# A change to a kernel

A Trainium2 kernel in raw Bass. Each change is traced through the code before it is run; then its result is given, and at the end why.

## The inputs

From the reference program:

~~~python
D_MODEL = 1024
BATCH = 1
SEQ = 256
DEPTH = 2
CTX_LEN = 256
GRID_W = 64
N_MOD = 9
NORM_EPS = 1e-6
D_FF = 2816
ATTN_HEADS = 8
ATTN_KV_HEADS = 2
ATTN_GROUP = ATTN_HEADS // ATTN_KV_HEADS
ATTN_HEAD_DIM = 128
WINDOW = 128
ATTN_BLOCK = 128
ROPE_THETA = 10000.0
GLA_HEADS = 4
GLA_KEY_DIM = 128
GLA_VALUE_DIM = 256
GLA_GATE_RANK = 16
GLA_GATE_TEMP = 16.0
GLA_CHUNK = 64
ATTN_Q_W = ATTN_HEADS * ATTN_HEAD_DIM
ATTN_KV_W = ATTN_KV_HEADS * ATTN_HEAD_DIM
GLA_K_W = GLA_HEADS * GLA_KEY_DIM
GLA_V_W = GLA_HEADS * GLA_VALUE_DIM
CTX_SIDE_COLS = (ATTN_KV_W, ATTN_KV_W, GLA_K_W, GLA_V_W, GLA_GATE_RANK, GLA_GATE_RANK)
QUERY_SIDE_COLS = (ATTN_Q_W, GLA_K_W, GLA_V_W, D_MODEL, D_MODEL)
N_CTX_SIDE = sum(CTX_SIDE_COLS)
IN_COLS = N_CTX_SIDE + sum(QUERY_SIDE_COLS)
kernel_name = 'hybrid_flow_backbone_block'
_drawn_inputs = setup_inputs
def setup_inputs(seed: int = 0) -> dict:
    key = jax.random.key(seed)
    ks = jax.random.split(key, 24)
    f32 = jnp.float32
    def nrm(k, shape, scale):
        return jax.random.normal(k, shape, f32) * scale
    return {
        'x': nrm(ks[0], (BATCH, SEQ, D_MODEL), 1.0),
        'c': nrm(ks[1], (BATCH, D_MODEL), 1.0),
        'ctx': nrm(ks[2], (BATCH, CTX_LEN, D_MODEL), 1.0),
        'c_ctx': nrm(ks[3], (D_MODEL,), 1.0),
        'w_mod': nrm(ks[4], (DEPTH, D_MODEL, N_MOD * D_MODEL), 0.5 * D_MODEL ** -0.5),
        'b_mod': nrm(ks[5], (DEPTH, N_MOD * D_MODEL), 0.02),
        'norm_w': 1.0 + nrm(ks[6], (DEPTH, 3, D_MODEL), 0.02),
        'ffn1_w13': nrm(ks[7], (DEPTH, D_MODEL, 2 * D_FF), D_MODEL ** -0.5),
        'ffn1_w2': nrm(ks[8], (DEPTH, D_FF, D_MODEL), D_FF ** -0.5),
        'ffn2_w13': nrm(ks[9], (DEPTH, D_MODEL, 2 * D_FF), D_MODEL ** -0.5),
        'ffn2_w2': nrm(ks[10], (DEPTH, D_FF, D_MODEL), D_FF ** -0.5),
        'w_in': nrm(ks[11], (DEPTH, D_MODEL, IN_COLS), D_MODEL ** -0.5),
        'q_norm_w': 1.0 + nrm(ks[12], (DEPTH, ATTN_HEAD_DIM), 0.02),
        'k_norm_w': 1.0 + nrm(ks[13], (DEPTH, ATTN_HEAD_DIM), 0.02),
        'attn_sink': nrm(ks[14], (DEPTH, ATTN_HEADS), 0.5),
        'gla_gate_w_fwd': nrm(ks[15], (DEPTH, GLA_GATE_RANK, GLA_K_W), GLA_GATE_RANK ** -0.5),
        'gla_gate_b_fwd': nrm(ks[16], (DEPTH, GLA_K_W), 0.1),
        'gla_gate_w_bwd': nrm(ks[17], (DEPTH, GLA_GATE_RANK, GLA_K_W), GLA_GATE_RANK ** -0.5),
        'gla_gate_b_bwd': nrm(ks[18], (DEPTH, GLA_K_W), 0.1),
        'gla_norm_w': 1.0 + nrm(ks[19], (DEPTH, GLA_VALUE_DIM), 0.02),
        'w_branch_attn': nrm(ks[20], (DEPTH, ATTN_Q_W, D_MODEL), ATTN_Q_W ** -0.5),
        'w_branch_gla': nrm(ks[21], (DEPTH, GLA_V_W, D_MODEL), GLA_V_W ** -0.5),
        'w_out': nrm(ks[22], (DEPTH, D_MODEL, D_MODEL), D_MODEL ** -0.5),
    }
def setup_inputs(seed=0):
    import zlib
    import numpy as np
    out = dict(_drawn_inputs(seed))
    spreads = {}
    factors = {'norm_w': 6.308,
     'q_norm_w': 8.0,
     'k_norm_w': 8.0,
     'attn_sink': 8.0,
     'gla_gate_w_fwd': 2.927,
     'gla_gate_b_fwd': 8.0,
     'gla_gate_w_bwd': 2.771,
     'gla_gate_b_bwd': 8.0,
     'gla_norm_w': 8.0}
    for name, (base, spread) in spreads.items():
        noise = np.random.default_rng([zlib.crc32(name.encode()), seed]).standard_normal(out[name].shape)
        drawn = base * np.exp(spread * noise) if base else spread * noise
        out[name] = jnp.asarray(drawn.astype(out[name].dtype))
    for name, factor in factors.items():
        out[name] = (out[name] * factor).astype(out[name].dtype)
    return out
~~~

## The kernel

This version passes the check below. Parts that the changes do not touch are left out, as marked.

~~~python
from contextlib import ExitStack
import numpy as np
import concourse.bass as bass
import concourse.mybir as mybir
F32 = mybir.dt.float32
F32R = mybir.dt.float32r
U8 = mybir.dt.uint8
ALU = mybir.AluOpType
ACT = mybir.ActivationFunctionType
AX = mybir.AxisListType
P = 128
D = 1024
LN_EXP = "natural_log_exp_and_others"
KT = D // P
S = 256
T2 = 2 * S
NTB = T2 // P
DEPTH = 2
N_MOD = 9
EPS = 1e-6
D_FF = 2816
# ... lines 22 to 31 left out
UW = 256
UN = KT * UW
# ... lines 34 to 62 left out
START = schedule()
# ... lines 64 to 80 left out
def hybrid_backbone(nc, a, out):
    ctx = ExitStack()
    with ctx:
        def sb(name, shape, dt=F32, stack=ctx):
            return stack.enter_context(nc.sbuf_tensor(name, shape, dt))
        def sem(name):
            return ctx.enter_context(nc.semaphore(name))
        PS = ctx.enter_context(nc.psum_tensor("PS", [P, 8, 512], F32))
        xT = sb("xT", [P, KT, T2])
        hH = sb("hH", [P, KT, T2], F32R)
        hL = sb("hL", [P, KT, T2], F32R)
        raw = sb("raw", [P, 2, UN])
        WH = sb("WH", [P, 2, UN], F32R)
        WL = sb("WL", [P, 2, UN], F32R)
# ... lines 95 to 102 left out
        ident = sb("ident", [P, P])
# ... lines 104 to 121 left out
        with ExitStack() as r:
            xin = sb("xin", [P, NTB, D], stack=r)
            rows = sb("rows", [P, 4, P], stack=r)
# ... lines 125 to 132 left out
        with ExitStack() as r:
# ... lines 134 to 148 left out
            with ExitStack() as r2:
# ... lines 150 to 155 left out
                with ExitStack() as r3:
                    lrT = sb("lrT", [P, T2], F32R, stack=r3)
                    gkq = sb("gkq", [P, 2, 2, T2], stack=r3)
                    gvn = sb("gvn", [P, NTB, DV], stack=r3)
# ... lines 160 to 165 left out
                    st = sb("st", [P, 6, DV], stack=r3)
                    dec = sb("dec", [P, 2, NTB], stack=r3)
        const_in = sem("const_in")
# ... lines 169 to 174 stand in the diff
        gw_zero = sem("gw_zero")
        gw_hi = sem("gw_hi")
        gw_lo = sem("gw_lo")
# ... lines 178 to 180 left out
        raw_in = [sem("raw_in0"), sem("raw_in1")]
        hi_ready = sem("hi_ready")
        lo_ready = sem("lo_ready")
        half_done = sem("half_done")
        y_done = sem("y_done")
        out_half = sem("out_half")
        vec_t = sem("vec_t")
        vec_ready = sem("vec_ready")
        cond_silu = sem("cond_silu")
# ... lines 190 to 202 left out
        x_t = sem("x_t")
        x_ready = sem("x_ready")
# ... lines 205 to 218 left out
        h_hi = sem("h_hi")
        h_ready = sem("h_ready")
# ... lines 221 to 223 left out
        gate_in = [sem("gate_in0"), sem("gate_in1")]
# ... lines 225 to 242 left out
        ident_in = sem("ident_in")
# ... lines 244 to 296 left out
        w13_d = [a[w][l].rearrange("(k p) c -> p k c", p=P) for l in range(DEPTH) for w in ("ffn1_w13", "ffn2_w13")]
# ... lines 298 to 301 left out
        def half(t, par, e, rows):
            if rows:
                return t[:, par, e * UN // 2:(e + 1) * UN // 2]
            return t[:, par, :].rearrange("p (k e c) -> p e k c", k=KT, e=2)[:, e]
# ... lines 306 to 343 left out
            return t[:, par, :].rearrange("p (k c) -> p k c", k=KT)[:, :, 2 * RANK * at:2 * RANK * (at + count)]
        def conditions(v):
            return range(1 if v >= X_ONLY else 2)
# ... lines 347 to 353 stand in the diff
        def norm_tokens(n):
            return T2 if n < 5 else S
        def halves(n):
            cs = range(norm_tokens(n) // S)
            return [(kt, c) for kt in range(FULL[n]) for c in cs] + [(kt, c) for c in cs for kt in range(FULL[n], KT)]
        def half_at(n, kt, c):
            return sum(len(halves(m)) for m in range(n)) + halves(n).index((kt, c)) + 1
        def adds_c(n):
            return (ADDED - 1) * (n - n // 3)
# ... lines 363 to 368 stand in the diff
            l, j = divmod(n, 3)
            u = START[("attn_proj", l)] if j == 1 else START[("ffn_in", 2 * l + j // 2)]
            return u, u + 1
        PAIR_OF = {START[("ffn_in", k)] + f: (f % 2, GROUPS * k + f // 2 + 1) for k in range(2 * DEPTH) for f in range(FT)}
# ... lines 373 to 382 stand in the diff
                dst = raw[:, n % 2, :].rearrange("p (k c) -> p k c", k=shape)
                sp.dma_start(dst, view).then_inc(raw_in[n % 2], 16)
            def load_pair(n, f, view):
                if n >= 2:
                    sp.wait_ge(lo_ready, 2 * n - 2)
                dst = raw[:, n % 2, :].rearrange("p (k e c) -> p e k c", k=KT, e=2)
                sp.dma_start(dst[:, 0], view[:, :, f * P:(f + 1) * P]).then_inc(raw_in[n % 2], 16)
                sp.dma_start(dst[:, 1], view[:, :, D_FF + f * P:D_FF + (f + 1) * P]).then_inc(gate_in[f % 2], 16)
            def load_first(kt, part):
                src = a["w_mod"][0][kt * P:(kt + 1) * P, 0:MW].rearrange("p (v e c) -> p e v c", v=2, e=2)[:, part]
                sp.dma_start(first_view(kt, part), src).then_inc(mfirst_in[part][kt], 16)
            def load_mod(p):
                (l, j), kt = divmod(FIRST_MODS + p // KT, N_MOD), p % KT
                if p == KT * (MODS_IN_FFN[1][0] - FIRST_MODS):
                    sp.wait_ge(br_done, 2 * KT)
                if p == KT * (LAST_MOD - FIRST_MODS):
                    sp.wait_ge(br_done, 4 * KT)
                if p < 2:
                    sp.wait_ge(mod_mm, p + 1)
# ... lines 402 to 413 stand in the diff
            for dst, name in ((swap, "c_swap"), (ropeC, "c_cos"), (ropeS, "c_sin"), (amask, "c_amask")):
                sp.dma_start(dst[:], a[name]).then_inc(const_in, 16)
            def load_gates(l):
                sp.wait_ge(gw_zero, l + 1)
                sp.dma_start(gw_raw[0:RANK, 0, :], a["gla_gate_w_fwd"][l]).then_inc(gw_in, 16)
                sp.dma_start(gw_raw[RANK:2 * RANK, 1, :], a["gla_gate_w_bwd"][l]).then_inc(gw_in, 16)
            for k in range(2 * DEPTH):
                l = k // 2
                if k % 2 == 1:
                    n = START[("attn_proj", l)]
                    cols = [COL["av"], COL["ak"]] + [COL["aq"] + j * UW for j in range(4)]
# ... lines 425 to 434 left out
                    sp.wait_ge(lo_ready, 2 * n - 2)
                    sp.dma_start(low_rank(raw, n % 2), win_d[l][:, :, COL["lr"]:COL["lr"] + 2 * RANK]).then_inc(raw_in[n % 2], 16)
# ... lines 437 to 459 left out
                for f in range(FT + 2):
# ... lines 461 to 465 left out
                    if k == 3 and f == 3:
                        sp.wait_ge(m_ready, DEPTH * KT)
# ... lines 468 to 474 left out
            for b in range(4):
                tok, own = b // 2, slice(b % 2 * 512, (b % 2 + 1) * 512)
                sp.wait_ge(out_ready, b + 1)
                sp.dma_start(out[0][tok * P:(tok + 1) * P, own], xout[:, tok, own]).then_inc(out_in_dram, 16)
            sp.wait_ge(out_in_dram, 16 * 4)
        @block.gpsimd
        def _(pool):
# ... lines 482 to 484 left out
            def diffs(l, q):
# ... lines 486 to 493 left out
                for v, m in enumerate(LEVELS):
# ... lines 495 to 506 left out
                    nc.gpsimd.tensor_tensor(ov[:, 1, :, 0, :], bv[:, 1, :, 0, :], bm, ALU.subtract).then_inc(lv_diff, 1)
# ... lines 508 to 514 left out
            for l in range(DEPTH):
# ... lines 516 to 518 left out
                nc.gpsimd.memset(gw_raw[:], 0.0).then_inc(gw_zero, 1)
                add_squares(3 * l + 1)
                for h in range(GH):
# ... lines 522 to 527 stand in the diff
            act.dma_start(rows[0:48, 3, :], a["norm_w"].rearrange("l j (r p) -> (l j r) p", p=P)).then_inc(rows_in, 16)
            for at, name in ((Q_NORM, "q_norm_w"), (K_NORM, "k_norm_w"), (BIAS_F, "gla_gate_b_fwd"),
                             (BIAS_B, "gla_gate_b_bwd"), (GLA_NORM, "gla_norm_w")):
                src = a[name].rearrange("l (r p) -> (l r) p", p=P)
                act.dma_start(rows[64 + at:64 + at + src.shape[0], 3, :], src).then_inc(rows_in, 16)
            def prep(n, rows=False, only=None):
                if n >= N_UNITS:
                    return
                act.wait_ge(raw_in[n % 2], (n // 2 + 1) * 16)
                if n >= 2:
                    act.wait_ge(half_done, 2 * n - 2)
                for e in range(2) if only is None else (only,):
                    if e and n in PAIR_OF:
# ... lines 541 to 547 stand in the diff
            act.wait_ge(eps_ready, 1)
            def square(n, kt, c=None):
                a0, a1 = (0, norm_tokens(n)) if c is None else (c * S, (c + 1) * S)
                act.wait_ge(x_ready, half_at(n, kt, a1 // S - 1))
                nc.scalar.activation(sq[:, kt, a0:a1], xT[:, kt, a0:a1], ACT.Square).then_inc(sq_done, (a1 - a0) // S)
            def norm(n):
                l, j = divmod(n, 3)
# ... lines 555 to 562 stand in the diff
                    if j != 2:
                        for kt in range(WAIT_C[n]):
                            square(n, kt, 1)
                def log(c):
                    own = slice(c * S, (c + 1) * S)
                    act.wait_ge(ss_done, 2 * n + c + 1)
                    nc.scalar.activation(rstd[:, own], PS[:, sum_bank(n, c), own], ACT.Ln, bias=epsc[:, 0:1], scale=1.0 / D).then_inc(ln_done, 1)
                def root(c):
                    own = slice(c * S, (c + 1) * S)
                    act.wait_ge(ln_done, 2 * n + c + 1)
                    nc.scalar.activation(rstd[:, own], rstd[:, own], ACT.Exp, scale=-0.5).then_inc(rstd_done, 1)
                def high(kt, c):
                    own = slice(c * S, (c + 1) * S)
                    shift = mod[:, (N_MOD * l + 3 * j) * KT + kt, c:c + 1]
                    if n == 0:
                        act.wait_ge(xn_done, first_at(kt, c))
                        nc.scalar.copy(hH[:, kt, own], sq[:, kt, own]).then_inc(h_hi, 1)
                        return
                    act.wait_ge(xn_done, norm_at(n, kt, c))
# ... lines 582 to 596 stand in the diff
                    return
                for kt in range(KT):
                    high(kt, 0)
                    if n and two and kt == 0:
                        square(n, WAIT_C[n], 1)
# ... lines 602 to 604 left out
                if n:
                    prep(second, only=0)
                    for kt in range(WAIT_C[n] + 1, KT):
                        square(n, kt, 1)
# ... lines 609 to 613 left out
            def ffn(k):
# ... lines 615 to 617 left out
                for i in range(GROUPS):
# ... lines 619 to 621 left out
                    act.wait_ge(half_done, 2 * (u + 1))
# ... lines 623 to 626 left out
                    if k == 3 and i in (1, 2):
                        act.wait_ge(out_t, i)
                        nc.scalar.copy(x_tok[i - 1], PS[:, 2 + 2 * i:4 + 2 * i, :].rearrange("p a (b c) -> p (a b) c", b=2)).then_inc(xtok_done, 1)
                    act.wait_ge(half_done, 2 * (u + 2))
                    nc.scalar.activation(sg[:, 1, 0:T], PS[:, 1, 0:T], ACT.Silu).then_inc(silu_done, 1)
                    act.wait_ge(gated_b, g + 1)
                    nc.scalar.copy(hidH[:, 2 * i:2 * i + 2, 0:T], sg[:, :, 0:T]).then_inc(hid_hi, 1)
# ... lines 634 to 638 left out
            def attn_proj(l):
                n = START[("attn_proj", l)]
                act.wait_ge(half_done, 2 * (n + 1))
                for b in (0, 2):
                    nc.scalar.copy(vH[:, b:b + 2, :], PS[:, 2 * b:2 * b + 2, 0:UW]).then_inc(v_hi, 1)
                def squares(j):
                    act.wait_ge(half_done, 2 * (n + j + 1))
# ... lines 646 to 658 left out
                def split(j):
                    for e, (t, T) in enumerate(qk_tiles(l, j)):
                        act.wait_ge(qk_rot, t + 1)
                        dst = kH[:, e, 0:T] if j == 1 else actH[:, 2 * (j - 2) + e, 0:T]
                        nc.scalar.copy(dst, qn[:, e, 0:T]).then_inc(qk_hi, 1)
# ... lines 664 to 684 left out
            def exps(l, i):
                A0, (kv, qb) = set0[l], SETS[l][i]
                k0, nkb = keys(qb)
# ... lines 688 to 695 left out
            def attention(l):
# ... lines 697 to 707 left out
                for i, (kv, qb) in enumerate(sets):
                    k0, nkb = keys(qb)
# ... lines 710 to 772 left out
            def gla_head(l, h, n):
# ... lines 774 to 847 left out
                act.wait_ge(half_done, 2 * (n + 4))
# ... lines 849 to 859 left out
            def gla(l):
# ... lines 861 to 863 left out
                for pr in range(2):
                    for z in range(2):
# ... lines 866 to 874 left out
                        act.wait_ge(half_done, 2 * (u + 1))
# ... lines 876 to 903 left out
        def _(dve):
            def prep(n, rows=False, only=None):
                if n >= N_UNITS:
                    return
                for e in range(2) if only is None else (only,):
# ... lines 909 to 923 stand in the diff
                if first and p:
                    dve.wait_ge(mod_turned, p // KT)
# ... lines 926 to 959 left out
            def first_scaled(c, k0, k1):
                own = slice(c * S, (c + 1) * S)
                dve.wait_ge(ss_done, c + 1)
                dve.wait_ge(rstd_done, c + 1)
                for kt in range(k0, k1):
                    nc.vector.tensor_tensor(sq[:, kt, own], xT[:, kt, own], rstd[:, own], ALU.mult).then_inc(xr_done, 1)
            def first_norm(c, part):
                own = slice(c * S, (c + 1) * S)
                dve.wait_ge(coef_ready, part + 1)
                dve.wait_ge(xr_done, FIRST_SCALED[part][c])
# ... lines 970 to 972 left out
                def low(kt):
                    dve.wait_ge(h_hi, first_at(kt, c))
# ... lines 975 to 983 stand in the diff
                if v > FIRST_MODS:
                    dve.wait_ge(mod_sum, v - FIRST_MODS)
# ... lines 986 to 991 left out
            def mod_columns(v):
                dve.wait_ge(mod_sum, v - 1)
                own = slice(KT * v, KT * (v + 1))
                for g in range(P // 32):
                    lanes = slice(32 * g, 32 * g + 32)
                    if v >= X_ONLY:
                        total = PS[lanes, 5, 0:32].rearrange("p (k g) -> p k g", g=4)[:, :, g].unsqueeze(2).to_broadcast([32, KT, 2])
                    else:
# ... lines 1000 to 1019 stand in the diff
                return mod[:, (N_MOD * l + j) * KT:(N_MOD * l + j + 1) * KT, :]
            def norm_coefs(n):
                l, j = divmod(n, 3)
# ... lines 1023 to 1025 left out
            def norm(n):
# ... lines 1027 to 1029 left out
                def scaled(kt, c):
                    own = slice(c * S, (c + 1) * S)
                    nc.vector.scalar_tensor_tensor(sq[:, kt, own], xT[:, kt, own], coefA[:, kt, c:c + 1], rstd[:, own],
                                                   ALU.mult, ALU.mult).then_inc(xn_done, 1)
                def low(kt, c):
                    own = slice(c * S, (c + 1) * S)
                    dve.wait_ge(h_hi, norm_at(n, kt, c))
                    nc.vector.scalar_tensor_tensor(hL[:, kt, own], sq[:, kt, own], shift[:, kt, c:c + 1],
                                                   hH[:, kt, own].bitcast(F32), ALU.add, ALU.subtract).then_inc(h_ready, 1)
# ... lines 1039 to 1065 left out
            def residual(n, kt, c):
                m = n - 1
                dve.wait_ge(coefg_ready, n)
                if m % 3 == 1:
                    u = START[("out", m // 3)]
                    if kt < FULL[n] or norm_tokens(n) == S:
                        dve.wait_ge(half_done, 2 * u + kt + 1)
                    elif (kt, c) == halves(n)[-1]:
                        dve.wait_ge(half_done, 2 * u + KT)
                    else:
                        dve.wait_ge(out_half, 2 * c + kt - FULL[n] + 1)
                else:
                    k = 2 * (m // 3) + m % 3 // 2
                    at = kt if kt < FULL[n] else kt + c * (KT - FULL[n])
                    if (kt, c) == halves(n)[-1]:
                        dve.wait_ge(half_done, 2 * START[("ffn_out", k)] + 2 * GROUPS)
                    else:
                        dve.wait_ge(y_done, (2 * KT - FULL[1] - 1) * k + at + 1)
                own = slice(c * S, (c + 1) * S)
                nc.vector.scalar_tensor_tensor(xT[:, kt, own], PS[:, kt, own], coefG[:, kt, c:c + 1], xT[:, kt, own],
                                               ALU.mult, ALU.add).then_inc(x_ready, 1)
# ... lines 1087 to 1095 left out
                n, steps, ends = START[("ffn_in", k)], mod_steps(k), mod_ends(k)
# ... lines 1097 to 1144 left out
            def attn_proj(l):
# ... lines 1146 to 1172 left out
                def low(j):
                    for e, (t, T) in enumerate(qk_tiles(l, j)):
                        dve.wait_ge(qk_hi, t + 1)
                        hi = kH[:, e, 0:T] if j == 1 else actH[:, 2 * (j - 2) + e, 0:T]
                        lo = kL[:, e, 0:T] if j == 1 else actL[:, 2 * (j - 2) + e, 0:T]
# ... lines 1178 to 1200 left out
            def maxima(l, i):
                A0, (kv, qb) = set0[l], SETS[l][i]
                k0, nkb = keys(qb)
# ... lines 1204 to 1219 left out
            def scale(l, i):
                A0, (kv, qb) = set0[l], SETS[l][i]
                k0, nkb = keys(qb)
# ... lines 1223 to 1232 left out
            def attention(l):
# ... lines 1234 to 1245 left out
                for i, (kv, qb) in enumerate(sets):
                    k0, nkb = keys(qb)
# ... lines 1248 to 1491 left out
        def _(pe):
            mm = nc.tensor.matmul
            def mm3(o, wh, wl, ah, al, start, stop, rest=False):
                mm(o, wh, ah, start=start, stop=False, skip_group_check=rest)
                mm(o, wh, al, start=False, stop=False, skip_group_check=rest)
                return mm(o, wl, ah, start=False, stop=stop, skip_group_check=rest)
            def weights(par):
                return (WH[:, par, :].rearrange("p (k c) -> p k c", k=KT), WL[:, par, :].rearrange("p (k c) -> p k c", k=KT))
            def unit_cols(n, bank, rh, rl, T, tiles=2, step=1, between=None):
                wh, wl = weights(n % 2)
                for m in range(tiles):
# ... lines 1503 to 1514 left out
                    ins.then_inc(half_done, 3 - tiles)
                    if between and m == 0 and tiles == 2:
                        between.pop(0)()
            def tile_cols(n, m, bank, rh, rl, T, k0=0, k1=KT):
                wh, wl = weights(n % 2)
                cols, o = slice(m * P, (m + 1) * P), PS[:, bank, 0:T]
                if k0 == 0:
                    pe.wait_ge(hi_ready, 2 * n + m + 1)
# ... lines 1523 to 1525 left out
                if k0 == 0:
                    pe.wait_ge(lo_ready, 2 * n + m + 1)
                for kt in range(k0, k1):
                    ins = mm(o, wl[:, kt, cols], rh[:, kt, 0:T], start=False, stop=kt == KT - 1)
                if k1 == KT:
                    ins.then_inc(half_done, 1)
            def cols_high(n, kt, c, bank, step=1):
                wh, wl = weights(n % 2)
# ... lines 1534 to 1538 left out
            def cols_low(n, kt, c, end, bank, step=1):
                wh, own = weights(n % 2)[0], slice(c * S, (c + 1) * S)
                for m in range(2):
                    ins = mm(PS[:, bank + m * step, own], wh[:, kt, m * P:(m + 1) * P], hL[:, kt, own], start=False, stop=kt == KT - 1)
                    if end:
                        ins.then_inc(half_done, 1)
            def rows_high(n, kt, c):
                wh, wl = weights(n % 2)
# ... lines 1547 to 1550 left out
            def rows_low(n, kt, c, end):
                wh = weights(n % 2)[0]
                for b in (2 * c, 2 * c + 1):
                    ins = mm(PS[:, (0, 1, 4, 5)[b], 0:UW], hL[:, kt, b * P:(b + 1) * P], wh[:, kt, :], start=False, stop=kt == KT - 1)
                if end:
                    ins.then_inc(half_done, 2)
            def first_two(norm, high, low, bank, way):
                n, cs = next_units(norm)[0], norm_tokens(norm) // S
                wh, wl = weights((n + 1) % 2)
                pe.wait_ge(lo_ready, 2 * n + 2)
                for c in range(cs):
                    own = slice(c * S, (c + 1) * S)
                    for kt in range(KT):
                        pe.wait_ge(h_hi, norm_at(norm, kt, c))
                        high(n, kt, c)
                        if kt:
                            pe.wait_ge(h_ready, norm_at(norm, kt - 1, c))
                            low(n, kt - 1, c, False)
                    pe.wait_ge(h_ready, norm_at(norm, KT - 1, c))
                    low(n, KT - 1, c, c == cs - 1)
                    for m in range(2):
                        cols, o = slice(m * P, (m + 1) * P), PS[:, bank + m * way, own]
                        pe.wait_ge(hi_ready, 2 * n + 2 + m + 1)
                        for kt in range(KT):
                            mm(o, wh[:, kt, cols], hH[:, kt, own], start=kt == 0, stop=False)
                            mm(o, wh[:, kt, cols], hL[:, kt, own], start=False, stop=False)
                        pe.wait_ge(lo_ready, 2 * n + 2 + m + 1)
                        for kt in range(KT):
                            ins = mm(o, wl[:, kt, cols], hH[:, kt, own], start=False, stop=kt == KT - 1)
                        if c == cs - 1:
# ... lines 1581 to 1643 stand in the diff
                for b in range(NTB):
                    o = PS[:, bank + b // 2, b % 2 * UW:b % 2 * UW + UW]
                    for kt in range(KT):
                        mm(o, hH[:, kt, b * P:(b + 1) * P], wh[:, kt, :], start=kt == 0, stop=False)
                        mm(o, hL[:, kt, b * P:(b + 1) * P], wh[:, kt, :], start=False, stop=False)
                    if b == 0:
                        pe.wait_ge(lo_ready, 2 * n + 2)
                    for kt in range(KT):
                        ins = mm(o, hH[:, kt, b * P:(b + 1) * P], wl[:, kt, :], start=False, stop=kt == KT - 1)
                    if between and b < NTB - 1:
                        between.pop(0)()
                ins.then_inc(half_done, 2)
# ... lines 1656 to 1666 left out
            def first_turn(part):
                if part == 0:
                    pe.wait_ge(first_row, 1)
                else:
                    pe.wait_ge(mod_row, 1)
                    pe.wait_ge(mod_done, 1)
                for q in (2 * part, 2 * part + 1):
                    ins = nc.tensor.transpose(PS[:, 5, q * P:(q + 1) * P], mrow[:, q * P:(q + 1) * P], ident[:])
                ins.then_inc(mod_t if part else first_t, 1)
# ... lines 1676 to 1684 left out
                for e in range(2):
                    ins = mm(PS[:, 4 + e, :], ones[:], mod_sums(0)[:, e * 512:(e + 1) * 512], start=True, stop=True)
                ins.then_inc(mod_sum, 1)
# ... lines 1688 to 1706 stand in the diff
                    pe.wait_ge(x_ready, half_at(n, sum_bank(n, c), norm_tokens(n) // S - 1))
                few = (KT - 2, KT - 1, 0) if c else (0, KT - 2, KT - 1)
                first, last = (0, KT - 1) if tiles else (few[0], few[-1])
                for kt in tiles or few:
                    if n and kt == 0 and c and FULL[n] == 0:
# ... lines 1712 to 1714 left out
                    else:
                        pe.wait_ge(sq_done, half_at(n, kt, c))
                    ins = mm(PS[:, sum_bank(n, c), own], ones[:], sq[:, kt, own], start=kt == first, stop=kt == last)
# ... lines 1718 to 1729 stand in the diff
                T, g0 = tokens(k), GROUPS * k
                n, ends = START[("ffn_in", k)], mod_ends(k)
                if k == 0:
# ... lines 1733 to 1744 left out
                def down(g, e, m, a0=0, a1=T):
                    f = 2 * g + e
                    wh = WH[:, (n + g) % 2, :].rearrange("p (k c) -> p k c", k=2)
                    wl = WL[:, (n + g) % 2, :].rearrange("p (k c) -> p k c", k=2)
                    return mm3(PS[:, m, a0:a1], wh[:, e, m * P:(m + 1) * P], wl[:, e, m * P:(m + 1) * P],
                               hidH[:, f, a0:a1], hidL[:, f, a0:a1], f == 0, f == FT - 1, a0 > 0)
                def down_rows(g, e, b):
                    f, tok, own = 2 * g + e, slice(b // 2 * P, (b // 2 + 1) * P), slice(b % 2 * 512, (b % 2 + 1) * 512)
                    wh = WH[:, (n + g) % 2, :].rearrange("p (k c) -> p k c", k=2)[:, e, own]
                    wl = WL[:, (n + g) % 2, :].rearrange("p (k c) -> p k c", k=2)[:, e, own]
# ... lines 1755 to 1757 left out
                if k == 3:
                    pe.wait_ge(mod_done, MODS)
                    for g in range(GROUPS - 1):
                        pe.wait_ge(hid_lo, g0 + g + 1)
                        for e in range(2):
                            pe.wait_ge(lo_ready, 2 * (n + g) + e + 1)
                            for b in range(4):
                                ins = down_rows(g, e, b)
                            ins.then_inc(half_done, 1)
                    g = GROUPS - 1
                    pe.wait_ge(hid_lo, g0 + g + 1)
                    pe.wait_ge(lo_ready, 2 * (n + g) + 2)
# ... lines 1770 to 1775 left out
                for e in range(2):
                    pe.wait_ge(lo_ready, 2 * n + e + 1)
# ... lines 1778 to 1791 left out
                ins.then_inc(half_done, 2)
# ... lines 1793 to 1820 left out
            def scores(l, i):
                A0, (kv, qb) = set0[l], SETS[l][i]
                k0, nkb = keys(qb)
# ... lines 1824 to 1872 left out
            def attention(l):
# ... lines 1874 to 1881 left out
                def values(i, blocks):
                    kv, qb = sets[i]
                    k0, nkb = keys(qb)
# ... lines 1885 to 1922 left out
            def rank_cols(l, k0, k1):
                n = START[("gla_proj", l)]
                both, wh = low_rank(WH, n % 2, 0, 2), low_rank(WH, n % 2)
# ... lines 1926 to 2066 left out
            def out_proj(l):
                T = qtokens(l)
                n = START[("out", l)]
                wh, wl = weights(n % 2)
# ... lines 2071 to 2105 left out
                wh, wl = weights(u % 2)
# ... lines 2107 to 2132 left out
def shape_constants():
    p = np.arange(P)
    tok = np.arange(S)
    half, quarter = P // 2, P // 4
# ... lines 2137 to 2161 left out
~~~

## The check

Each version is built for the chip and then run in the instruction-level simulator with its race detector on. The run must end, and the outputs must be finite and agree with the reference within bounds. A version can fail by a data race, a semaphore race, a deadlock, NaN or inf, wrong values, a read of memory that it has not written, or a refusal by the build. The simulator fills memory that was never written with NaN and refuses most reads of bytes that still belong to an earlier tile.

## Change 1, to the kernel above

~~~diff
--- before.py
+++ after.py
@@ -169,6 +169,11 @@
         ones_in = sem("ones_in")
         mfirst_in = [[sem(f"mfirst_in{e}{i}") for i in range(KT)] for e in range(2)]
         x_in = sem("x_in")
+        ctx_in = sem("ctx_in")
+        cond_in = sem("cond_in")
+        cond_t = sem("cond_t")
+        first_hi = sem("first_hi")
+        first_lo = sem("first_lo")
         rows_in = sem("rows_in")
         sink_in = sem("sink_in")
         gw_in = sem("gw_in")
@@ -347,7 +352,7 @@
         def mod_sums(c):
             return mraw[:, 1, c * D:(c + 1) * D]
         ADDED = 6
-        FULL = [KT, 0, 6, 0, 0, 0, 0]
+        FULL = [0, 0, 6, 0, 0, 0, 0]
         WAIT_C = [None, 4, 6, 4, 4, None]
         def sum_bank(n, c):
             return (6 if n == 0 else 4) if c else 0
@@ -363,6 +368,10 @@
         def norm_at(n, kt, c):
             return KT * (2 * n + c) + kt + 1
         HALF = KT // 2
+        def first_raw(u, e, kh):
+            return raw[:, e, :].rearrange("p (k f c) -> p f k c", k=KT, f=2)[:, u, kh * HALF:(kh + 1) * HALF]
+        def first_cols(t, u, e, kh):
+            return half(t, u, e, False)[:, kh * HALF:(kh + 1) * HALF]
         def first_at(kt, c):
             return KT * (kt // HALF) + HALF * c + kt % HALF + 1
         def next_units(n):
@@ -373,10 +382,8 @@
         block = ctx.enter_context(nc.Block())
         @block.sync
         def _(sp):
-            sp.dma_start(rows[0:16, 2, :], a["cond_rows"]).then_inc(rows_in, 16)
-            sp.dma_start(ident[:], a["c_ident"]).then_inc(ident_in, 16)
             sp.dma_start(xin[:, 0:2, :], a["x"][0].rearrange("(t p) d -> p t d", p=P)).then_inc(x_in, 16)
-            sp.dma_start(xin[:, 2:4, :], a["ctx"][0].rearrange("(t p) d -> p t d", p=P)).then_inc(x_in, 16)
+            sp.dma_start(xin[:, 2:4, :], a["ctx"][0].rearrange("(t p) d -> p t d", p=P)).then_inc(ctx_in, 16)
             def load(n, view, shape=KT):
                 if n >= 2:
                     sp.wait_ge(lo_ready, 2 * n - 2)
@@ -402,12 +409,16 @@
                 else:
                     sp.wait_ge(mod_acc, 2 * (p - 1))
                 sp.dma_start(mod_buf(p), a["w_mod"][l][kt * P:(kt + 1) * P, j * D:(j + 1) * D]).then_inc(mraw_in[p % 2], 16)
+            def load_first_weights(kh):
+                for e, landed in ((0, raw_in[kh]), (1, gate_in[kh])):
+                    dst = raw[:, e, :].rearrange("p (k c) -> p k c", k=KT)[:, kh * HALF:(kh + 1) * HALF]
+                    sp.dma_start(dst, w13_d[0][:, kh * HALF:(kh + 1) * HALF, e * D_FF:e * D_FF + UW]).then_inc(landed, 16)
             for kt in range(KT):
                 load_first(kt, 0)
-            for f in range(2):
-                load_pair(START[("ffn_in", 0)] + f, f, w13_d[0])
+            load_first_weights(0)
             for kt in range(KT):
                 load_first(kt, 1)
+            load_first_weights(1)
             sp.dma_start(lmask_f[:], a["c_lmask"]).then_inc(lmask_in, 16)
             sp.dma_start(fold[:], a["c_fold"]).then_inc(fold_in, 16)
             sp.dma_start(negsink[:], a["attn_sink"].rearrange("l h -> (l h)").partition_broadcast(P)).then_inc(sink_in, 16)
@@ -522,6 +533,8 @@
                     diffs(l, GH * l + h)
         @block.scalar
         def _(act):
+            act.dma_start(ident[:], a["c_ident"]).then_inc(ident_in, 16)
+            act.dma_start(rows[0:16, 2, :], a["cond_rows"]).then_inc(cond_in, 16)
             act.dma_start(ones[:], a["c_ones"]).then_inc(ones_in, 16)
             act.dma_start(rows[0:72, 0, :], a["b_mod"][0].rearrange("(r p) -> r p", p=P)).then_inc(rows_in, 16)
             act.dma_start(rows[0:72, 1, :], a["b_mod"][1].rearrange("(r p) -> r p", p=P)).then_inc(rows_in, 16)
@@ -541,7 +554,7 @@
                         f, count = PAIR_OF[n]
                         act.wait_ge(gate_in[f], 16 * count)
                     nc.scalar.copy(half(WH, n % 2, e, rows), half(raw, n % 2, e, rows)).then_inc(hi_ready, 1)
-            act.wait_ge(vec_t, 3)
+            act.wait_ge(cond_t, 1)
             act.wait_ge(cst_zero, 1)
             nc.scalar.activation(cst[:, :, 0:2].rearrange("p k c -> p c k"), PS[:, 7, 0:16].rearrange("p (c k) -> p c k", c=2),
                                  ACT.Silu).then_inc(cond_silu, 1)
@@ -555,8 +568,9 @@
                 second, two = next_units(n)[1], norm_tokens(n) == T2
                 nc.scalar.preload_act_table_set(LN_EXP)
                 if n == 0:
-                    for kt in range(KT):
-                        square(n, kt)
+                    for c in range(2):
+                        for kt in range(KT):
+                            square(n, kt, c)
                 else:
                     for kt in range(KT - 2 if j == 2 else 0, KT):
                         square(n, kt, 0)
@@ -582,15 +596,23 @@
                     nc.scalar.activation(hH[:, kt, own], sq[:, kt, own], ACT.Identity, bias=shift).then_inc(h_hi, 1)
                 log(0)
                 root(0)
+                def first_cast(u, e, kh):
+                    act.wait_ge(gate_in[kh] if e else raw_in[kh], 16)
+                    nc.scalar.copy(first_cols(WH, u, e, kh), first_raw(u, e, kh)).then_inc(hi_ready if kh else first_hi, 1)
                 if n == 0:
-                    prep(0)
+                    for u in range(2):
+                        first_cast(u, 0, 0)
                     for kt in range(HALF):
                         high(kt, 0)
-                    prep(1)
+                    for u in range(2):
+                        first_cast(u, 1, 0)
                     log(1)
                     root(1)
                     for kt in range(HALF):
                         high(kt, 1)
+                    for e in range(2):
+                        for u in range(2):
+                            first_cast(u, e, 1)
                     for c in range(2):
                         for kt in range(HALF, KT):
                             high(kt, c)
@@ -909,15 +931,17 @@
                     dve.wait_ge(hi_ready, 2 * n + e + 1)
                     nc.vector.tensor_tensor(half(WL, n % 2, e, rows), half(raw, n % 2, e, rows),
                                             half(WH, n % 2, e, rows).bitcast(F32), ALU.subtract).then_inc(lo_ready, 1)
+            for c in range(2):
+                own = slice(c * S, (c + 1) * S)
+                for kt in range(KT):
+                    dve.wait_ge(x_t, c * KT + kt + 1)
+                    nc.vector.tensor_copy(xT[:, kt, own], PS[:, kt, own]).then_inc(x_ready, 1)
             dve.wait_ge(vec_t, 1)
             nc.vector.tensor_copy(bmodT[:, 0:72], PS[:, 5, 0:72])
             nc.vector.tensor_copy(bmodT[:, 72:144], PS[:, 5, 128:200])
             dve.wait_ge(vec_t, 2)
             nc.vector.tensor_copy(nwT[:], PS[:, 6, 0:48])
             nc.vector.tensor_copy(vecT[:], PS[:, 6, 64:88]).then_inc(vec_ready, 1)
-            for kt in range(KT):
-                dve.wait_ge(x_t, kt + 1)
-                nc.vector.tensor_copy(xT[:, kt, :], PS[:, kt, :]).then_inc(x_ready, 2)
             def mod_part(p):
                 first = p % KT == 0
                 dve.wait_ge(mraw_in[p % 2], 16 * (p // 2 + 1))
@@ -975,9 +999,15 @@
                     nc.vector.tensor_tensor(hL[:, kt, own], sq[:, kt, own], hH[:, kt, own].bitcast(F32), ALU.subtract).then_inc(h_ready, 1)
                 for kt in range(part * HALF, (part + 1) * HALF):
                     whole(kt)
+                if part == c == 0:
+                    first_rest(1, 0, 0)
                 for kt in range(part * HALF, (part + 1) * HALF):
                     low(kt)
-            FIRST_SCALED = [[KT, KT + HALF], [2 * KT, 2 * KT]]
+            def first_rest(u, e, kh):
+                dve.wait_ge(hi_ready if kh else first_hi, 2 * e + u + 1)
+                nc.vector.tensor_tensor(first_cols(WL, u, e, kh), first_raw(u, e, kh), first_cols(WH, u, e, kh).bitcast(F32),
+                                        ALU.subtract).then_inc(lo_ready if kh else first_lo, 1)
+            FIRST_SCALED = [[HALF, KT], [KT + HALF, 2 * KT]]
             def mod_fold(v):
                 n = 32 * len(conditions(v))
                 dve.wait_ge(mod_acc, 2 * KT * (v - 1))
@@ -1000,20 +1030,25 @@
                         total = PS[lanes, 5, 0:64].rearrange("p (c k g) -> p k c g", c=2, g=4)[:, :, :, g]
                     ins = nc.vector.tensor_tensor(mod[lanes, own, :], total, bmodT[lanes, own].unsqueeze(2).to_broadcast([32, KT, 2]), ALU.add)
                 ins.then_inc(mod_done, 1)
-            first_scaled(0, 0, KT)
+            first_scaled(0, 0, HALF)
             first_rows(0)
-            prep(0, only=0)
+            first_rest(0, 0, 0)
             first_columns(0)
             first_coefs(0)
             first_norm(0, 0)
-            prep(0, only=1)
-            prep(1)
+            first_rest(0, 1, 0)
+            first_rest(1, 1, 0)
             first_scaled(1, 0, HALF)
             first_norm(1, 0)
-            first_scaled(1, HALF, KT)
+            for c in range(2):
+                first_scaled(c, HALF, KT)
+            first_rest(0, 0, 1)
+            first_rest(1, 0, 1)
             first_rows(1)
             first_columns(1)
             first_coefs(1)
+            first_rest(0, 1, 1)
+            first_rest(1, 1, 1)
             for c in range(2):
                 first_norm(c, 1)
             def modcol(l, j):
@@ -1581,63 +1616,40 @@
                             ins.then_inc(half_done, 1)
                         elif norm and m == 0:
                             sums(norm, 1)
-            def first_tile(part, c, u, m, k0=0, k1=HALF):
-                wh, wl = weights(u)
-                own, o = slice(c * S, (c + 1) * S), PS[:, 2 + u - 2 * m, c * S:(c + 1) * S]
-                if part == c == k0 == 0:
-                    pe.wait_ge(lo_ready, 2 * u + m + 1)
-                for kt in range(part * HALF + k0, part * HALF + k1):
-                    if u == m == 0:
-                        pe.wait_ge(h_ready, first_at(kt, c))
-                    ins = mm3(o, wh[:, kt, m * P:(m + 1) * P], wl[:, kt, m * P:(m + 1) * P],
-                              hH[:, kt, own], hL[:, kt, own], kt == 0 and c == 0, kt == KT - 1, c > 0)
+            def first_group(part, c, tiles, between=None):
+                kts = range(part * HALF, (part + 1) * HALF)
+                hi, lo = (hi_ready, lo_ready) if part else (first_hi, first_lo)
+                def sweep(u, m, w, h, start=False, stop=False):
+                    own = slice(c * S, (c + 1) * S)
+                    for kt in kts:
+                        pe.wait_ge(h_ready if h is hL else h_hi, first_at(kt, c))
+                        ins = mm(PS[:, 2 + u - 2 * m, own], weights(u)[w][:, kt, m * P:(m + 1) * P], h[:, kt, own],
+                                 start=start and kt == 0, stop=stop and kt == KT - 1, skip_group_check=c > 0)
+                    return ins
+                for u, m in tiles:
+                    pe.wait_ge(hi, 2 * m + u + 1)
+                    sweep(u, m, 0, hH, start=c == 0)
+                if between:
+                    between()
+                for u, m in tiles:
+                    pe.wait_ge(lo, 2 * m + u + 1)
+                    sweep(u, m, 1, hH)
+                for u, m in tiles:
+                    ins = sweep(u, m, 0, hL, stop=True)
                 if part and c:
-                    ins.then_inc(half_done, 1)
-            def first_pair(part, c, u):
-                wh, wl = weights(u)
-                own, kts = slice(c * S, (c + 1) * S), range(part * HALF, (part + 1) * HALF)
-                def product(m, kt, w, h, start=False, stop=False):
-                    return mm(PS[:, 2 + u - 2 * m, own], w[:, kt, m * P:(m + 1) * P], h[:, kt, own], start=start, stop=stop,
-                              skip_group_check=c > 0)
-                for m in range(2):
-                    if part == c == 0:
-                        pe.wait_ge(hi_ready, 2 * u + m + 1)
-                    for kt in kts:
-                        if u == m == 0:
-                            pe.wait_ge(h_hi, first_at(kt, c))
-                        product(m, kt, wh, hH, kt == 0 and c == 0)
-                if part == c == 0:
-                    pe.wait_ge(lo_ready, 2 * u + 1)
-                for kt in kts:
-                    product(0, kt, wl, hH)
-                for m in range(2):
-                    for kt in kts:
-                        if u == m == 0:
-                            pe.wait_ge(h_ready, first_at(kt, c))
-                        ins = product(m, kt, wh, hL, stop=m == 0 and kt == KT - 1)
-                    if part and c and m == 0:
-                        ins.then_inc(half_done, 1)
-                if part == c == 0:
-                    pe.wait_ge(lo_ready, 2 * u + 2)
-                for kt in kts:
-                    ins = product(1, kt, wl, hH, stop=kt == KT - 1)
-                if part and c:
-                    ins.then_inc(half_done, 1)
+                    ins.then_inc(half_done, 2)
             def first_units():
-                for u in range(2):
-                    first_pair(0, 0, u)
-                first_pair(0, 1, 0)
+                first_group(0, 0, [(0, 0), (1, 0)])
+                first_group(0, 0, [(0, 1), (1, 1)])
                 for kt in range(HALF):
                     first_piece(kt, 1)
-                first_tile(0, 1, 1, 0)
+                first_group(0, 1, [(0, 0), (1, 0)])
                 for kt in range(HALF, KT):
                     first_piece(kt, 1)
-                first_tile(0, 1, 1, 1, 0, 2)
-                first_turn(1)
-                first_tile(0, 1, 1, 1, 2, HALF)
+                first_group(0, 1, [(0, 1), (1, 1)], between=lambda: first_turn(1))
                 for c in range(2):
                     for u in range(2):
-                        first_pair(1, c, u)
+                        first_group(1, c, [(u, 0), (u, 1)])
             def unit_rows(n, bank, between=None):
                 pe.wait_ge(hi_ready, 2 * n + 2)
                 wh, wl = weights(n % 2)
@@ -1688,19 +1700,16 @@
             def nothing():
                 pass
             pe.wait_ge(ident_in, 16)
-            pe.wait_ge(rows_in, 16 * 9)
-            nc.tensor.transpose(PS[:, 5, 0:72], rows[0:72, 0, :], ident[0:72, 0:72])
-            nc.tensor.transpose(PS[:, 5, 128:200], rows[0:72, 1, :], ident[0:72, 0:72]).then_inc(vec_t, 1)
-            nc.tensor.transpose(PS[:, 6, 0:48], rows[0:48, 3, :], ident[0:48, 0:48])
-            nc.tensor.transpose(PS[:, 6, 64:88], rows[64:88, 3, :], ident[64:88, 64:88]).then_inc(vec_t, 1)
-            nc.tensor.transpose(PS[:, 7, 0:16], rows[0:16, 2, :], ident[0:16, 0:16]).then_inc(vec_t, 1)
-            pe.wait_ge(x_in, 32)
-            pe.wait_ge(vec_ready, 1)
-            pe.wait_ge(cond_silu, 1)
-            for kt in range(KT):
-                for t in range(NTB):
-                    ins = nc.tensor.transpose(PS[:, kt, t * P:(t + 1) * P], xin[:, t, kt * P:(kt + 1) * P], ident[:])
-                ins.then_inc(x_t, 1)
+            pe.wait_ge(cond_in, 16)
+            nc.tensor.transpose(PS[:, 7, 0:16], rows[0:16, 2, :], ident[0:16, 0:16]).then_inc(cond_t, 1)
+            for c in range(2):
+                pe.wait_ge(ctx_in if c else x_in, 16)
+                for kt in range(KT):
+                    if c == 0 and kt == KT - 1:
+                        pe.wait_ge(cond_silu, 1)
+                    for t in (2 * c, 2 * c + 1):
+                        ins = nc.tensor.transpose(PS[:, kt, t * P:(t + 1) * P], xin[:, t, kt * P:(kt + 1) * P], ident[:])
+                    ins.then_inc(x_t, 1)
             def sums(n, c, tiles=None):
                 own = slice(c * S, (c + 1) * S)
                 if n:
@@ -1718,12 +1727,17 @@
                 if kt == last:
                     ins.then_inc(ss_done, 1)
             pe.wait_ge(ones_in, 16)
-            pe.wait_ge(x_ready, 2)
             sums(0, 0, range(KT))
             pe.wait_ge(x_ready, 2 * KT)
+            pe.wait_ge(rows_in, 16 * 8)
+            nc.tensor.transpose(PS[:, 5, 0:72], rows[0:72, 0, :], ident[0:72, 0:72])
+            nc.tensor.transpose(PS[:, 5, 128:200], rows[0:72, 1, :], ident[0:72, 0:72]).then_inc(vec_t, 1)
+            nc.tensor.transpose(PS[:, 6, 0:48], rows[0:48, 3, :], ident[0:48, 0:48])
+            nc.tensor.transpose(PS[:, 6, 64:88], rows[64:88, 3, :], ident[64:88, 64:88]).then_inc(vec_t, 1)
             for kt in range(KT):
                 first_piece(kt, 0)
             sums(0, 1, range(2))
+            pe.wait_ge(vec_ready, 1)
             first_turn(0)
             sums(0, 1, range(2, KT))
             def ffn(k):
~~~

### Trace

1. The diff in order.
 - Semaphores: adds `ctx_in`, `cond_in`, `cond_t`, `first_hi`, `first_lo`.
 - `FULL[0]` goes from KT to 0, so the order of `halves(0)` changes.
 - Adds `first_raw` (views of `raw`) and `first_cols` (views of WH/WL).
 - sync: cond rows and ident leave the queue; x and ctx get separate semaphores; the two `load_pair` calls become `load_first_weights(0/1)` into `raw[:, e]`.
 - scalar: issues ident and cond; waits `cond_t`; squares go per half; eight `first_cast` replace `prep(0)`, `prep(1)`.
 - vector: x copies go per half and precede the vector copies; `first_rest` replaces `prep`; `FIRST_SCALED` and the call order change.
 - tensor: `first_group` replaces `first_tile`/`first_pair`; transposes are reordered over banks 0-7; the `x_ready` 2 wait goes; `vec_ready` moves after `sums(0, 1, range(2))`.

2. Layout of the first weights. `load_first_weights` puts columns `e * D_FF` to `+UW` (256) in `raw[:, e]`, k rows 4kh to 4kh+3. `first_raw(u, e, kh)` splits those 256 columns as f=2, c=128 and takes f=u. This is columns u*128 of half e, which is what `load_pair` gave unit u. `first_cols` writes WH slot u, column half e, and `weights(u)[w][:, kt, m * P:...]` reads it with m=e. Shapes are [128, 4, 128] on both sides. The values match.

3. Counts of the casts. ACT order with kh=0 is (u0,e0), (u1,e0), (u0,e1), (u1,e1), giving `first_hi` 1 to 4. With kh=1 the same order gives `hi_ready` 1 to 4. `first_rest` waits `2 * e + u + 1`: (0,0)=1, (1,0)=2, (0,1)=3, (1,1)=4. DVE calls run (0,0,0), then (1,0,0) inside `first_norm(0, 0)`, then (0,1,0), (1,1,0); with kh=1 they run (0,0), (1,0), (0,1), (1,1). `first_group` waits `2 * m + u + 1`. All agree, and the totals of `hi_ready` and `lo_ready` stay 4 for two units.

4. Can unit 2 overwrite `raw[:, 0]` early? Its load waits `lo_ready` 2, which is now (0,0,1) and (1,0,1), the last readers of `raw[:, 0]`; the kh=0 readers are earlier on DVE, and the ACT casts are upstream through `hi_ready`. Unit 3 waits 4, after the last reader of `raw[:, 1]`. `raw_in[kh]` and `gate_in[kh]` get 16 each, as the old pairs gave, and ACT has passed both waits of 16 before the next increment is allowed. `prep(2)` waits `half_done` 2: the final `first_group(1, 1, [(0,0),(0,1)])` adds 2 after the last use of slot 0, and the next call makes 4. No reuse fault.

5. Per-half x. `half_at(0, kt, c)` is now 8c+kt+1. DVE copies c=0 kt 0..7 (`x_ready` 1..8), then c=1 (9..16). `x_t` follows the same order. `square(n, kt, c)` waits `half_at` and adds 1 to `sq_done`: kt=0,c=1 waits 9, the last waits 16. `sums` waits `sq_done` at the same index. The totals of `x_ready` and `sq_done` stay 16.

6. `xr_done`: c0 k0-3 gives 4, c1 k0-3 gives 8, c0 k4-7 gives 12, c1 gives 16. `FIRST_SCALED` is [[4, 8], [12, 16]]. `first_at` numbers part, then c, then kt, as ACT `high` and DVE run. Correct.

7. `rows_in` now has two b_mod, norm_w and five small loads: 8, and the wait is 16*8. Cond has its own semaphore. The cond transpose writes bank 7 columns 0:16; x's kt=7 waits `cond_silu` before writing bank 7. Banks 5 and 6 take vector transposes only after `x_ready` 16. `first_turn(0)` rewrites bank 5 only after `vec_ready`. `first_piece`'s output bank is left out; it now precedes `vec_ready`.

8. Deadlock? PE: cond, x, `sums(0,0)` (ACT squares), vector transposes, eight pieces, two sums, `vec_ready`, `first_turn(0)`. DVE: x copies, vector copies, `first_scaled(0)` (needs `ss_done` 1 and `rstd_done` 1, both reachable), `first_rows(0)`, `first_rest(0,0,0)` (ACT casts it right after `root(0)`), columns, norm. `first_rest(1,0,0)` needs `first_hi` 2, cast before ACT's first `high`. `first_rest(0,1,0)` needs `first_hi` 3, cast after the four `high(kt, 0)` whose inputs `whole` already made. `first_scaled(1)` needs `ss_done` 2, which PE makes after `first_turn(0)`. `first_rows(1)` needs PE's part-1 pieces, reached after the groups on `first_lo` 4 and c=1 `h_ready`, all earlier on DVE. `first_turn(1)` then has `mod_row`. No cycle.

9. Accumulation. Banks are 2+u-2m = 2, 3, 0, 1. With c=0, kt=0, `start=c == 0` clears the whole bank's bits. The c=1 columns then hold clear bits, so their first write overwrites the stale transposes and later ones add, as the Trainium skill's PSUM page states. No other start enters those banks between: `sums(0,1)` is bank 6, `first_turn(1)` bank 5. Per tile, hi*hi, lo*hi and hi*lo are all summed over 8 kt. `stop` is on the last hL sweep.

10. Bank sharing. Does PE write a bank while DVE reads its other half? PE's c=1 transposes write `PS[:, kt, 256:512]` after only `ctx_in`, while DVE may still copy `PS[:, kt, 0:256]`. Likewise `sums(0, 0)` writes bank 0 columns 0:256 on `sq_done` 1, while DVE may be reading columns 256:512; the removed `x_ready` 2 wait stood there. `sums(0, 1, range(2))` writes bank 6 columns 256:512 before `vec_ready`, while DVE reads columns 0:88. Bytes are disjoint in all three, but the PSUM page counts a same bank × quadrant access at the same time as a collision. This stays open.

11. How likely is overlap in time? For the transposes, PE has a full pass over eight banks before returning to bank 0, and ctx arrives after x, so DVE is probably ahead. For bank 6, eight `first_piece` lie between. For bank 0, seven further transposed banks lie between `x_t` 9 and the sums, against DVE's remaining c=0 copies; if DVE lags by about that much the two meet. The unchanged `residual` reads bank kt for c=0 on `out_half` or `y_done` while c=1 of the same bank is still to be written; any wait holding those writes is in left-out lines, so it settles nothing.

12. Every semaphore count, slot and value closes. The riskiest access is `sums(0, 0)` into bank 0: its bytes are protected by `pe.wait_ge(sq_done, half_at(n, kt, c))`, which follows `x_ready` of kt 0, c 0, but the bank's other half is kept apart only by timing. A bank conflict is possible rather than certain; no other fault is found. The forecast is a pass, with a PSUM bank conflict as the main alternative.

Verdict before the run: it passes the check (chance of passing: 66 in 100).

### Result

The version failed with a data race.

~~~text
PsumBankConflict: PSUM bank conflict (core 0): PE WRITE(PS) and the earlier DVE READ(PS) both use PSUM bank 0, partitions 0-31, and nothing orders them: the earlier instruction is DVE instruction #1 and engine PE is only synchronized with DVE instructions through #0.
Prior Instruction I-3921 : DVE TensorCopy wait:S[x_t]>=1 out=[dt.float32@xT_set:[[4096, 128], [1, 256]]] in=[dt.float32@PS_set:[[4096, 128], [1, 256]]]  update:S[x_ready]++1
Current Instruction I-7912 :  PE Matmult wait:S[ctx_in]>=16 out=[dt.float32@PS_set+256:[[4096, 128], [1, 128]]] in=[dt.float32@ident_set:[[128, 128], [1, 128]], dt.float32@xin_set+2048:[[4096, 128], [1, 128]]] start_tensor_calc=True stop_tensor_calc=True is_transpose=True tile_size=(128, 128) tile_position=(0, 0) 
~~~

## Trying a fix

Step 10 found this: I-7912, PE's ctx transpose into bank 0 at offset 256, waits only `ctx_in` 16, while I-3921, DVE's copy signalling `x_ready` 1, may still read it. Each ctx bank needs `x_ready` kt+1; step 10's bank 0 and bank 6 sums need 9 and `vec_ready`.

~~~diff
--- before.py
+++ after.py
@@ -1706,4 +1706,6 @@
                 pe.wait_ge(ctx_in if c else x_in, 16)
                 for kt in range(KT):
+                    if c:
+                        pe.wait_ge(x_ready, kt + 1)
                     if c == 0 and kt == KT - 1:
                         pe.wait_ge(cond_silu, 1)
@@ -1728,4 +1730,5 @@
                     ins.then_inc(ss_done, 1)
             pe.wait_ge(ones_in, 16)
+            pe.wait_ge(x_ready, KT + 1)
             sums(0, 0, range(KT))
             pe.wait_ge(x_ready, 2 * KT)
@@ -1735,8 +1738,8 @@
             nc.tensor.transpose(PS[:, 6, 0:48], rows[0:48, 3, :], ident[0:48, 0:48])
             nc.tensor.transpose(PS[:, 6, 64:88], rows[64:88, 3, :], ident[64:88, 64:88]).then_inc(vec_t, 1)
+            pe.wait_ge(vec_ready, 1)
             for kt in range(KT):
                 first_piece(kt, 0)
             sums(0, 1, range(2))
-            pe.wait_ge(vec_ready, 1)
             first_turn(0)
             sums(0, 1, range(2, KT))
~~~

DVE raises `x_ready` in bank order, so kt+1 covers the x copy of bank kt and 9 covers the ctx copy of bank 0. `vec_ready` needs only transposes already issued, and its wait now also precedes the pieces, whose bank is not printed. Every awaited increment depends on earlier PE work, so no cycle is added. A second conflict or an aliased tensor in left-out lines, hidden by this early failure, is the remaining risk. Chance of passing: 80 in 100.

The patched version passed the check.

The run confirms that the patched version passes the check; it was not run on a chip. The waits on `x_ready` supply real order and cure the fault. Moving `vec_ready` ahead of the pieces adds more order than bank 6 needs: the first eight `first_piece` calls can no longer overlap DVE's vector copies. That placement rests on a piece bank that is not printed. No run tested the three hunks separately.

## Why change 1 failed

The rule comes from the message: two engines on one PSUM bank and the same partitions must be ordered, whichever columns they touch. In the passing kernel, PE filled all four blocks of a bank before `x_t`, and `pe.wait_ge(x_ready, 2)` held it before `sums(0, 0, ...)` reused bank 0.

The Trainium skill's PSUM page measures a collision error and wrong reads for TensorE writes against VectorE reads, disjoint columns included.

The trace in hindsight. Step 10 found the exact pair: "PE's c=1 transposes write `PS[:, kt, 256:512]` after only `ctx_in`". Step 11 then let it go: "DVE is probably ahead". The assumption was that a likely gap in time counts as order. The check runs with a race detector, so a missing order can fail a version whatever the likely timing. The PE loop printed in the diff has no `x_ready` wait between its two passes. It waits on `x_in`, `ctx_in` and `cond_silu`, and none of them orders it after the x copies: the message has PE synchronized with DVE only through instruction #0, and the first x copy is #1.

Step 12 ranked `sums(0, 0)` as riskiest, though the second-pass transposes reach bank 0 earlier, and called a bank conflict "possible rather than certain", though the order itself was plainly missing.

The other two sites of step 10, `sums(0, 0)` in bank 0 and `sums(0, 1, range(2))` in bank 6, are both guarded in the patched version. Neither was reported in the failing run, so whether each would fail alone is not run; waits inside `first_piece` are not printed. The counts in steps 3, 5, 6 and 7 hold.

To carry over. When a change splits one pass over PSUM banks into two, check that the second pass's write to each bank is ordered, directly or through other waits, after the other engine's access from the first pass in the same 32-partition quadrant, even for disjoint columns. A gap in time is no order, and neither is a wait on a DMA that does not itself follow that access.
